# A change to a kernel

A Trainium2 kernel in raw Bass. Each change is traced through the code before it is run; then its result is given, and at the end why.

## The inputs

From the reference program:

~~~python
D_MODEL = 1024
BATCH = 1
SEQ = 2048
DEPTH = 1
DEC_BATCH = 1
DEC_SEQ = 64
PAST_LEN = 512
CHUNK = 64
N_HEADS = 8
HEAD_DIM = 64
ATTN_DIM = N_HEADS * HEAD_DIM
CONV_DIM = D_MODEL - ATTN_DIM
CONV_GROUPS = 8
CONV_W = 3
D_FF = 4 * D_MODEL
Q_BLOCK = 128
EPS = 1e-6
NEG_INF = -1e30
PROJ_DIM = 3 * ATTN_DIM + N_HEADS + 3 * CONV_DIM
kernel_name = "hymba_fox_shortconv_streaming_step"
_drawn_inputs = setup_inputs
def setup_inputs(seed: int = 0) -> dict:
    key = jax.random.key(seed)
    ks = jax.random.split(key, 24)
    f32 = jnp.float32
    nrm = lambda k, s, sc: jax.random.normal(k, s, f32) * sc
    gain = lambda k, s: 1.0 + 0.05 * jax.random.normal(k, s, f32)
    return {
        "x_prompt": nrm(ks[0], (BATCH, SEQ, D_MODEL), 1.0),
        "x_sample": nrm(ks[1], (DEC_BATCH, DEC_SEQ, D_MODEL), 1.0),
        "cache_k": nrm(ks[2], (DEPTH, DEC_BATCH, PAST_LEN, N_HEADS, HEAD_DIM), 1.0),
        "cache_v": nrm(ks[3], (DEPTH, DEC_BATCH, PAST_LEN, N_HEADS, HEAD_DIM), 1.0),
        "cache_logf": jax.nn.log_sigmoid(jax.random.uniform(ks[4], (DEPTH, DEC_BATCH, PAST_LEN, N_HEADS), f32, 1.0, 5.0)
                                          + jax.random.normal(ks[5], (DEPTH, DEC_BATCH, PAST_LEN, N_HEADS), f32)),
        "state_conv": nrm(ks[6], (DEPTH, DEC_BATCH, CONV_W - 1, CONV_DIM), 1.0),
        "g_pre_mix": gain(ks[7], (DEPTH, D_MODEL)),
        "w_in": nrm(ks[8], (DEPTH, D_MODEL, PROJ_DIM), D_MODEL ** -0.5),
        "b_f": jax.random.uniform(ks[9], (DEPTH, N_HEADS), f32, 1.0, 5.0),
        "conv_w": nrm(ks[10], (DEPTH, CONV_W, CONV_DIM), CONV_W ** -0.5),
        "g_attn_out": gain(ks[11], (DEPTH, ATTN_DIM)),
        "g_conv_out": gain(ks[12], (DEPTH, CONV_DIM)),
        "w_o": nrm(ks[13], (DEPTH, D_MODEL, D_MODEL), D_MODEL ** -0.5),
        "g_post_mix": gain(ks[14], (DEPTH, D_MODEL)),
        "g_pre_mlp": gain(ks[15], (DEPTH, D_MODEL)),
        "w_up": nrm(ks[16], (DEPTH, D_MODEL, D_FF), D_MODEL ** -0.5),
        "w_down": nrm(ks[17], (DEPTH, D_FF, D_MODEL), D_FF ** -0.5),
        "g_post_mlp": gain(ks[18], (DEPTH, D_MODEL)),
    }
def setup_inputs(seed=0):
    import zlib
    import numpy as np
    out = dict(_drawn_inputs(seed))
    spreads = {}
    factors = {}
    for name, (base, spread) in spreads.items():
        noise = np.random.default_rng([zlib.crc32(name.encode()), seed]).standard_normal(out[name].shape)
        drawn = base * np.exp(spread * noise) if base else spread * noise
        out[name] = __import__('jax').numpy.asarray(drawn.astype(out[name].dtype))
    for name, factor in factors.items():
        out[name] = (out[name] * factor).astype(out[name].dtype)
    return out
~~~

## The kernel

This version passes the check below. Parts that the changes do not touch are left out, as marked.

~~~python
import concourse.bass as bass
from concourse import mybir
from contextlib import ExitStack
import math
F32 = mybir.dt.float32
F32R = mybir.dt.float32r
ALU = mybir.AluOpType
ACT = mybir.ActivationFunctionType
AX = mybir.AxisListType
P = 128
D = 1024
SEQ = 2048
# ... lines 13 to 15 left out
HEADS = 8
HD = 64
# ... lines 18 to 24 left out
KB = D // P
# ... lines 26 to 29 left out
CJ = CD // P
# ... lines 31 to 39 left out
FIRST = [g[0] * P for g in GROUPS]
WIDE = [(ROWS if g == 2 else FIRST[g + 1]) - FIRST[g] for g in range(3)]
CW = [w // 2 for w in WIDE]
# ... lines 43 to 46 left out
W_SLOTS = 5
class Prefetch:
    def __init__(self, nc, ctx, sem):
        def region(name, size):
            base = nc.sbuf_base
            ctx.enter_context(nc.sbuf_tensor(name, [P, size // 4], F32))
# ... lines 53 to 56 left out
        at = self.rows_at
# ... lines 58 to 71 left out
        self.gains = ctx.enter_context(nc.sbuf_tensor("mix_gains", [P, KB], F32))
def load_queries_keys(sp, dr, head, q_hi, q_lo, k_hl, loaded):
    lines = bass.ds(head * HD, HD)
    for half in range(2):
# ... lines 76 to 87 left out
def project_inputs(nc, io, dr, sem, ident, pre):
    ctx = ExitStack()
    with ctx:
        def sb(name, shape, dt=F32):
            return ctx.enter_context(nc.sbuf_tensor(name, shape, dt))
# ... lines 93 to 97 left out
        w_raw = nc.alloc_sbuf_tensor_at("w_raw", [P, 2, KB, P], F32, offset=pre.tail_at)
        w_hi = sb("w_hi", [P, W_SLOTS, KB, P], F32R)
        w_lo = sb("w_lo", [P, W_SLOTS, KB, P], F32R)
# ... lines 101 to 126 left out
        before = sb("before", [P, LB, HEADS])
# ... lines 128 to 134 left out
        bank = [ctx.enter_context(nc.psum_tensor(f"proj{i}", [P, 512], F32)) for i in range(4)]
        h_bank = [ctx.enter_context(nc.psum_tensor(f"turn{i}", [P, 512], F32)) for i in range(2)]
        side = [ctx.enter_context(nc.psum_tensor(f"side{i}", [P, 512], F32)) for i in range(2)]
# ... lines 138 to 146 left out
        w_loaded = [sem(f"w_loaded{i}") for i in range(2)]
        w_hi_done, w_lo_done = sem("w_hi_done"), sem("w_lo_done")
# ... lines 149 to 167 left out
        blank = sem("blank")
# ... lines 169 to 257 left out
        def _(sp):
# ... lines 259 to 267 left out
            def store_q(g, j, n):
                done = 2 * (CJ * g + j) + n + 1
                rows, cols = slice(j * P, (j + 1) * P), slice(FIRST[g] + n * CW[g], FIRST[g] + (n + 1) * CW[g])
# ... lines 271 to 274 left out
            def store_k(g, j, n):
                done = 2 * (CJ * g + j) + n + 1
                rows, cols = slice(j * P, (j + 1) * P), slice(FIRST[g] + n * CW[g], FIRST[g] + (n + 1) * CW[g])
# ... lines 278 to 299 left out
            def store_conv(g, j):
                sp.wait_ge(conv_done, 2 * (CJ * g + j + 1))
                rows = slice(j * P, (j + 1) * P)
# ... lines 303 to 351 left out
            weights, rows = 5, 8
# ... lines 353 to 608 left out
        def _(dve):
# ... lines 610 to 615 left out
            def normalise(t):
                n = rows_of(t)
                place = x_in[0:n, t % 4, :]
# ... lines 619 to 726 left out
            def cumulate():
# ... lines 728 to 734 left out
                dve.scalar_tensor_tensor(ncum[:, :], side[SIDE_SUM % 2][:, 0:LB * HEADS], -1.0, before[:, :, :].rearrange("p a h -> p (a h)"),
                                         ALU.mult, ALU.subtract).then_inc(ncum_done, 1)
# ... lines 737 to 743 left out
            dve.tensor_tensor(wf[:, :, HEADS:], wf_raw[:, :, :], wf[:, :, 0:HEADS].bitcast(F32), ALU.subtract).then_inc(wf_done, 1)
# ... lines 745 to 807 left out
        def _(pe):
# ... lines 809 to 819 left out
            def multiply(g, p, n):
                u, i = unit(g, p, n), weight_of(g, p)
                out = take_bank(u)
                pe.wait_ge(w_lo_done, i + 1)
# ... lines 824 to 836 left out
            def value(g, i):
                u, t = unit(g, V_AT, i), GROUPS[g][i]
                out, n = take_bank(u), rows_of(t)
                pe.wait_ge(w_lo_done, WEIGHTS * g + 3 * CJ)
# ... lines 841 to 908 left out
            pe.transpose(side[0][:, 0:24], par_rows[:, :], ident[0:24, 0:24]).then_inc(side_done, 1)
            forget_rows(0)
            for g in range(3):
                for p in range(PLACES):
# ... lines 913 to 916 left out
                    if p == V_AT:
                        for i in range(len(GROUPS[g])):
                            value(g, i)
                            if i == 0 and t is not None:
# ... lines 921 to 923 left out
                    elif not (g == 0 and p < 2):
                        for n in range(2):
# ... lines 926 to 928 left out
                            if n == 0 and t is not None:
# ... lines 930 to 940 left out
            pe.transpose(out[0:4 * CJ, 0:P], tails[:, :, :].rearrange("p a j -> p (a j)"), ident[:, :]).then_inc(side_done, 1)
S_BANKS, T_BANKS, O_BANKS = 3, 3, 2
P_BUFS = 4
# ... lines 944 to 950 stand in the diff
        self.k, self.head, self.g, self.par = k, head, g, head % 2
        self.extra = g == EXTRA
        self.tiles = [QT] if self.extra else list(range(4 * g, 4 * g + 4))
        self.n = len(self.tiles)
        self.rows = slice(SEQ, ROWS) if self.extra else slice(4 * g * P, 4 * g * P + 4 * P)
        self.wide = P if self.extra else 512
        self.set = 0 if self.extra else g % 2
        self.before = None
# ... lines 959 to 961 left out
    def __init__(self, kind, group, at, tile=None, n=None, col=None, width=None, blocks=None, cols=None, turn=None, first=False, last=False):
        self.kind, self.group, self.at, self.par, self.g = kind, group, at, group.par, group.g
# ... lines 964 to 967 left out
def attention_steps():
# ... lines 969 to 972 left out
    for head in range(HEADS):
        for g in GROUP_ORDER:
            q = Group(len(groups), head, g)
            same = [p for p in groups if p.set == q.set and not (q.extra and p.head == head)]
# ... lines 977 to 983 left out
                    q.scores.append(step("S", q, tile=tile, n=n, col=col, width=width, last=n == len(pieces) - 1))
# ... lines 985 to 1001 left out
def attention_order(groups):
# ... lines 1003 to 1007 left out
    def end(engine, x):
# ... lines 1009 to 1041 left out
    while True:
        chosen = None
        for engine, kinds in FIRST_CHOICE.items():
# ... lines 1045 to 1051 left out
        if chosen is None:
            return queues
        start, engine, _, x = chosen
# ... lines 1055 to 1063 left out
def attend(nc, dr, sem, ident, pre, spent, front, block):
    ctx = ExitStack()
    with ctx:
        def sb(name, shape, dt=F32):
            return ctx.enter_context(nc.sbuf_tensor(name, shape, dt))
# ... lines 1069 to 1074 left out
        assert nc.sbuf_base == front.early_at + AXIS_BYTES
        nck = [pre.nck, sb("nck1", [P, LKEYS])]
        assert nc.sbuf_base >= front.early_end and nc.sbuf_base == front.rows_at
        sets = [sb("scores_a", [P, 4 * 1536]), sb("scores_b", [P, 4 * 2048])]
# ... lines 1079 to 1087 stand in the diff
        nmax = sb("nmax", [P, QM])
        total = sb("total", [P, QM])
        rtotal = sb("rtotal", [P, 2, 32])
        rtotal_t = sb("rtotal_t", [P, 2, 32])
        s_bank = [ctx.enter_context(nc.psum_tensor(f"s_bank{i}", [P, 512], F32)) for i in range(S_BANKS)]
        t_bank = [ctx.enter_context(nc.psum_tensor(f"t_bank{i}", [P, 512], F32)) for i in range(T_BANKS)]
        o_bank = [ctx.enter_context(nc.psum_tensor(f"o_bank{i}", [P, 512], F32)) for i in range(O_BANKS)]
        blank, recip_blank = sem("att_blank"), sem("recip_blank")
# ... lines 1096 to 1102 left out
        lo_done = sem("lo_done")
        used = sem("used")
        o_taken = sem("o_taken")
        added = sem("added")
# ... lines 1107 to 1112 stand in the diff
        final = {q.g: q for q in groups if q.head == HEADS - 1}
        last_turns = final[3].turns
        ALL_TAKEN = groups[-1].scores[-1].at + 1
        ALL_TURNED = groups[-1].turns[-1].at + 1
# ... lines 1117 to 1120 left out
            g, i = tile // 4, tile % 4
            pitch = 512 * (g + 1)
            return sets[g % 2][:, i * pitch:i * pitch + (tile + 1) * P]
        def loaded(head, first, fetched, each):
            if head == 0:
                return first[0], each
            return fetched[head % 2], each * ((head + 1) // 2)
        def sums(q):
            m = q.maxima[0].at % QM
            return slice(m, m + q.n)
        def wide(q):
            return q.rows.stop - q.rows.start
        @block.sync
        def _(sp):
            def store_scales(q):
                line = dr["rtotal"][q.head:q.head + 1, q.rows]
                pieces = line.rearrange("o (c b r) -> (o b) c r", c=q.n, r=32)
                sp.wait_ge(recip_done, q.k + 1)
                for b in range(wide(q) // (32 * q.n)):
                    sp.dma_start(pieces[b], rtotal_t[32 * b:32 * b + q.n, q.k % 2, :]).then_inc(rtotal_stored, 16)
            def load_scales(q):
                sp.wait_ge(rtotal_stored, 16 * q.stores)
                if q.k >= 2:
                    sp.wait_ge(att_done, q.k - 1)
                line = dr["rtotal"][q.head:q.head + 1, q.rows]
# ... lines 1146 to 1163 stand in the diff
            front.load_rows(sp)
            store(groups[-1])
            for q in groups[-A_BUFS:]:
                stored(q)
        @block.gpsimd
        def _(pool):
            pool.memset(q_hi[1][:, ROWS:].bitcast(F32), 0.0)
            pool.memset(q_lo[1][:, ROWS:].bitcast(F32), 0.0).then_inc(blank, 1)
            pool.memset(v_hl[1][:, QT, :].bitcast(F32), 0.0).then_inc(blank, 1)
            for s in spent:
                pool.sem_clear(s)
            def fetch(head):
                par = head % 2
                pool.wait_ge(blank, 2)
# ... lines 1178 to 1197 stand in the diff
                    pool.wait_ge(taken, S_BANKS + ALL_TAKEN)
                    front.set_ones(pool)
# ... lines 1200 to 1208 stand in the diff
        def _(act):
# ... lines 1210 to 1216 stand in the diff
                    at = tile_at(x.tile) if x.tile < QT else tile_at(QT)[:, 0:PAST + DEC]
                    act.wait_ge(nmax_done, x.at + 1)
                    act.activation(at, at, ACT.Exp, bias=nmax[:, m:m + 1], accum_out=total[:, m:m + 1]).then_inc(exp_done, 1)
                elif x.kind == "T":
                    act.wait_ge(turned, 1 + x.at + 1)
                    act.wait_ge(used, x.at + 1)
# ... lines 1223 to 1233 stand in the diff
        def _(dve):
            dve.sem_inc(taken, S_BANKS)
            dve.sem_inc(lo_done, T_BANKS)
            dve.memset(rtotal[:, :, :], 0.0).then_inc(recip_blank, 1)
            dve.wait_ge(recip_blank, 1)
            def step(x):
                q, par = x.group, x.par
                if x.kind == "S":
                    m = x.maximum.at % QM
                    if x is q.scores[0]:
                        if q.before:
                            dve.wait_ge(turned, 1 + q.before.turns[-1].at + 1)
                        if q.g == 0:
                            dve.wait_ge(*loaded(q.head, pre.nck_loaded, nck_fetched, 16))
# ... lines 1248 to 1251 left out
                    dve.tensor_tensor_reduce(out=tile_at(x.tile)[:, x.col:x.col + x.width], in0=s_bank[x.at % S_BANKS][:, 0:x.width],
                                             in1=nck[par][:, key:key + x.width], scale=1.0, scalar=4 * NEG, op0=ALU.add, op1=ALU.max,
# ... lines 1254 to 1258 left out
                else:
                    if x is last_turns[0]:
# ... lines 1261 to 1270 left out
                    dve.tensor_tensor(p_lo[:, x.at % P_BUFS, x.cols], t_bank[x.at % T_BANKS][:, x.cols], p_hi[:, x.at % P_BUFS, x.cols].bitcast(F32),
                                      ALU.subtract).then_inc(lo_done, 1)
# ... lines 1273 to 1275 left out
        def _(pe):
            pe.sem_inc(turned, 1)
            pe.sem_inc(used, P_BUFS)
            def step(x):
                q, par = x.group, x.par
                if x.kind == "S":
                    if q.g == 0 and x is q.scores[0]:
                        pe.wait_ge(*loaded(q.head, pre.qk_loaded, qk_fetched, 96))
# ... lines 1284 to 1293 left out
                elif x.kind == "T":
                    pe.wait_ge(exp_done, q.maxima[-1].at + 1)
                    pe.wait_ge(lo_done, x.at + 1)
                    bank = t_bank[x.at % T_BANKS]
# ... lines 1298 to 1305 left out
                else:
                    t, bank = x.turn, o_bank[q.k % O_BANKS]
                    pe.wait_ge(lo_done, T_BANKS + t.at + 1)
                    if x.first:
                        pe.wait_ge(*loaded(q.head, pre.v_loaded, v_fetched, 48))
                        pe.wait_ge(o_taken, q.k + 1)
                    for i, j in enumerate(x.blocks):
                        if q.extra:
                            out, at, vb = bank[:, 0:P], slice(i * P, (i + 1) * P), QT if j == CB else QT + 1 + j
                        else:
                            out, at, vb = bank[:, x.cols], x.cols, j
# ... lines 1317 to 1321 left out
        return {
            "scores_free": lambda pe: pe.wait_ge(taken, S_BANKS + ALL_TAKEN),
            "turns_free": lambda pe: pe.wait_ge(lo_done, T_BANKS + ALL_TURNED),
            "outputs_free": lambda pe: pe.wait_ge(o_taken, O_BANKS + len(groups)),
        }
AXIS_BYTES = 2 * RT * P * 4 + (ROWS + PAST) * 4
class MixFront:
    def __init__(self, nc, io, dr, sem, pre):
        self.io, self.dr, self.gains = io, dr, pre.gains
        self.end = pre.rows_at
# ... lines 1332 to 1338 stand in the diff
        self.rows_in_at = self.end
        self.a_in = self.tile("a_in", [P, 2, CJ, P])
        self.c_in = self.tile("c_in", [P, 2, CJ, P])
        self.squares = self.tile("mix_squares", [P, 2, CJ, P])
# ... lines 1343 to 1347 left out
        self.ones = self.tile("mix_ones", [P, 1])
        self.d_ac, self.r_ac = (self.tile(n, [P, 2, 2]) for n in ("d_ac", "r_ac"))
        self.early_end = self.end
        self.rows_at = self.end = self.early_at + AXIS_BYTES + LKEYS * 4
# ... lines 1352 to 1373 stand in the diff
                         allow_slow_non_contiguous=True).then_inc(self.S["gains_loaded"], 16)
    def load_first(self, sp):
        attn, conv = (self.dr[n].rearrange("(j p) r -> p j r", p=P) for n in ("attn_t", "conv_t"))
# ... lines 1377 to 1379 left out
        sp.dma_start(self.c_in[:, 1, :, :], conv[:, :, 0:P]).then_inc(self.c_loaded[1], 16)
    def load_rows(self, sp):
        sp.dma_start(self.g_post[:, :], self.io["g_post_mix"].to_broadcast([P, D])).then_inc(self.S["g_late_loaded"], 16)
# ... lines 1383 to 1397 stand in the diff
        dve.memset(self.c_in[:, 0, :, DEC:], 0.0).then_inc(self.S["blank"], 1)
        dve.memset(self.a_in[:, 0, :, DEC:], 0.0).then_inc(self.S["blank"], 1)
        dve.memset(self.x_in[DEC:, 0, :], 0.0).then_inc(self.S["blank"], 1)
# ... lines 1401 to 1404 left out
    def firsts(self, act, t, s):
        S = self.S
        if isinstance(t, int) and t == 0:
            act.wait_ge(S["blank"], 2)
# ... lines 1409 to 1411 left out
        act.activation(self.a_hi[:, s], self.a_in[:, s], ACT.Copy).then_inc(S["a_hi_done"], 1)
# ... lines 1413 to 1415 left out
        act.activation(self.c_hi[:, s], self.c_in[:, s], ACT.Copy).then_inc(S["c_hi_done"], 1)
    def sum_blocks(self, pool, t, s):
        S, q = self.S, self.squares
        if isinstance(t, int) and t == 0:
            pool.wait_ge(S["blank"], 2)
        for n, (rows, loaded) in enumerate(((self.a_in, self.a_loaded), (self.c_in, self.c_loaded))):
            pool.wait_ge(loaded[s], self.seen(t, s))
            if self.later(t, 1):
                pool.wait_ge(S["blocks_summed"], t)
            pool.tensor_tensor(q[:, n], rows[:, s], rows[:, s], ALU.mult).then_inc(S["squared"], 1)
        pool.wait_ge(S["squared"], 2 * t + 2)
        pool.tensor_tensor(q[:, :, 0:2, :], q[:, :, 0:2, :], q[:, :, 2:4, :], ALU.add).then_inc(S["halves_summed"], 1)
# ... lines 1428 to 1430 left out
        pool.tensor_tensor(self.square_sums[:, :, :], q[:, :, 0, :], q[:, :, 1, :], ALU.add).then_inc(S["blocks_summed"], 1)
    def rests(self, pool, t, s):
        S = self.S
        pool.wait_ge(S["a_hi_done"], t + 1)
        pool.tensor_tensor(self.a_lo[:, s], self.a_in[:, s], self.a_hi[:, s].bitcast(F32), ALU.subtract).then_inc(S["a_lo_done"], 1)
        pool.wait_ge(S["c_hi_done"], t + 1)
        pool.tensor_tensor(self.c_lo[:, s], self.c_in[:, s], self.c_hi[:, s].bitcast(F32), ALU.subtract).then_inc(S["c_lo_done"], 1)
def mix_rows(nc, io, dr, sem, ident, early, front, block, last_rows):
    ctx = ExitStack()
    with ctx:
        w_hi, w_lo, ones, a_in, c_in, square_sums = front.w_hi, front.w_lo, front.ones, front.a_in, front.c_in, front.square_sums
# ... lines 1442 to 1448 left out
        front.end = early.end
        junk = front.tile("junk", [P, D])
        scaled = front.tile("scaled", [P, D])
# ... lines 1452 to 1459 left out
        S, a_loaded, c_loaded, x_loaded = front.S, front.a_loaded, front.c_loaded, front.x_loaded
# ... lines 1461 to 1484 left out
        def _(sp):
            def load_ac(t, s):
# ... lines 1487 to 1490 left out
                sp.dma_start(a_in[:, s, :, 0:n], dr["attn_t"].rearrange("(j p) r -> p j r", p=P)[:, :, bass.ds(row, n)]).then_inc(a_loaded[s], 16)
# ... lines 1492 to 1511 left out
        def _(pool):
            def step(t, s):
# ... lines 1514 to 1516 left out
                if isinstance(t, int) and 11 <= t < 15:
                    for half in range(2):
                        pool.wait_ge(h2_stored[half], 96 - 32 * half)
# ... lines 1520 to 1523 left out
        def _(act):
# ... lines 1525 to 1540 left out
            def take_part(t, s):
# ... lines 1542 to 1545 left out
                act.activation(part[:, :], a_bank[:, :], ACT.Copy, scale=r_ac[:, s, 0:1]).then_inc(S["part_done"], 1)
            def back_out(t, s):
                if not isinstance(t, int) or t >= 2:
                    act.wait_ge(h2_stored[s], h2_seen(t - 2, s))
                for b in range(2):
                    act.wait_ge(S["h2_turned"], 2 * t + b + 1)
                    to = h2_hi[:, s, 4 * b:4 * b + 4]
                    act.activation(to if is_split(t) else to.bitcast(F32), h_bank[b][:, :].rearrange("p (k n) -> p k n", k=4), ACT.Copy).then_inc(S["h2_hi_done"], 1)
# ... lines 1554 to 1589 left out
        def _(dve):
            def front_variance(t, s):
                dve.wait_ge(S["rows_summed"], t + 1)
                dve.tensor_scalar(d_ac[:, s, :], q_bank[:, 0:2], 1.0 / CD, EPS, ALU.mult, ALU.add).then_inc(S["var_ac"], 1)
# ... lines 1594 to 1596 left out
            def mix(t, s):
                dve.wait_ge(S["c_mult"], t + 1)
                dve.wait_ge(S["part_done"], t + 1)
                dve.scalar_tensor_tensor(mixed[:, :], c_bank[:, :], r_ac[:, s, 1:2], part[:, :], ALU.mult, ALU.add).then_inc(S["mixed_done"], 1)
            def back_norm(t, s):
                dve.wait_ge(S["sq_m"], t + 1)
                dve.tensor_scalar(d_m[:, :], s_m[:, :], 1.0 / D, EPS, ALU.mult, ALU.add).then_inc(S["var_m"], 1)
# ... lines 1604 to 1606 left out
                dve.scalar_tensor_tensor(scaled[:, :], mixed[:, :], r_m[:, :], g_post[:, :], ALU.mult, ALU.mult).then_inc(S["scaled_done"], 1)
# ... lines 1608 to 1611 left out
                dve.tensor_tensor(x2[:, s, :], scaled[:, :], x_in[:, s, :], ALU.add).then_inc(S["x2_done"], 1)
            def back_second(t, s):
                dve.wait_ge(S["sq_2"], t + 1)
                dve.tensor_scalar(d_2[:, :], s_2[:, :], 1.0 / D, EPS, ALU.mult, ALU.add).then_inc(S["var_2"], 1)
# ... lines 1616 to 1620 left out
                dve.scalar_tensor_tensor(h2[:, :], x2[:, s, :], r_2[:, :], g_mlp[:, :], ALU.mult, ALU.mult).then_inc(S["h2_done"], 1)
            def h2_rest(t, s):
                for b in range(2):
                    dve.wait_ge(S["h2_hi_done"], 2 * t + b + 1)
                    dve.tensor_tensor(h2_lo[:, s, 4 * b:4 * b + 4], h_bank[b][:, :].rearrange("p (k n) -> p k n", k=4),
                                      h2_hi[:, s, 4 * b:4 * b + 4].bitcast(F32), ALU.subtract).then_inc(S["h2_lo_done"], 1)
            front_variance(0, 0)
            front_root(0, 0)
            dve.wait_ge(S["blank"], 3)
            dve.wait_ge(S["g_late_loaded"], 32)
# ... lines 1631 to 1646 left out
        def _(pe):
# ... lines 1648 to 1653 left out
            def multiply(bank, hi, lo, s, k0, done, halves=(0, 1)):
                for half in halves:
                    cols = slice(512 * half, 512 * half + 512)
                    for j in range(CJ):
                        for i, (a, w) in enumerate(((hi, w_hi), (hi, w_lo), (lo, w_hi))):
                            mm = pe.matmul(bank[:, cols], a[:, s, j, :], w[:, k0 + j, cols], start=(j == 0 and i == 0), stop=(j == CJ - 1 and i == 2))
# ... lines 1660 to 1673 stand in the diff
            def step(t, s):
                later = not isinstance(t, int) or t >= 1
                if is_tile(t) and later:
                    pe.wait_ge(S["part_done"], t)
# ... lines 1678 to 1704 left out
COUNT = [len(x) for x in ITEMS]
FIRST_ITEM = [sum(COUNT[:g]) for g in range(3)]
FIRST_TILE = [CHUNKS * f for f in FIRST_ITEM]
PRODUCTS = 7
ROWS_OF = [0, 5, 1, 4, 2, 6, 3]
BANK_OF = [0, 1, 2, 3, 0, 1, 2]
# ... lines 1711 to 1713 left out
H_BYTES = 2 * KH * 3 * P * 4
# ... lines 1715 to 1723 left out
class EarlyLoads:
    def __init__(self, nc, io, dr, sem):
        self.nc, self.io, self.dr = nc, io, dr
# ... lines 1727 to 1729 left out
        self.w_raw = nc.alloc_sbuf_tensor_at("m_raw_up", [P, KB, FC], F32, offset=self.base)
        self.h_at = self.end = self.base + self.w_bytes
        self.rows = []
# ... lines 1733 to 1736 left out
        self.w_loaded, self.h_loaded = sem("m_w_loaded"), [sem(f"m_first_rows{n}") for n in range(2)]
    def reuse(self, sem, front, keep):
        self.up = self.nc.alloc_sbuf_tensor_at("m_up_plain", [P, 2, 2, KB, FC], F32R, offset=front.early_at)
        self.head = self.nc.alloc_sbuf_tensor_at("m_up_head", [P, 2, KB, FC], F32R, offset=front.head_at)
        self.head_hi_done, self.w_hi_done, self.w_lo_done = sem("m_head_hi_done"), sem("m_w_hi_done"), sem("m_w_lo_done")
# ... lines 1742 to 1748 left out
    def banks(self):
        self.bank = [self.keep.enter_context(self.nc.psum_tensor(f"up_bank{i}", [P, 512], F32)) for i in range(2)]
        return self.bank
    def load_weights(self, sp):
        sp.dma_start(self.w_raw[:, :, :], self.io["w_up"].rearrange("o (k p) f -> (o p) k f", p=P)[:, :, 0:FC]).then_inc(self.w_loaded, 16)
    def load_rows(self, pool, n, part):
        h = self.rows[2 * n + part]
        rows = self.dr[("h2_hi", "h2_lo")[part]].rearrange("(k p) r -> p k r", p=P)
        if n == 0:
            pool.dma_start(h[:, :, 2 * P:], rows[:, :, SEQ:ROWS]).then_inc(self.h_loaded[0], 16)
        pool.dma_start(h[:, :, 0:2 * P], rows[:, :, 2 * n * P:2 * n * P + 2 * P]).then_inc(self.h_loaded[n], 16)
    def load_down(self, sp):
        sp.dma_start(self.dn_raw[:, :, :], self.io["w_down"].rearrange("o (f p) d -> (o p) f d", p=P)[:, 0:2, :]).then_inc(self.dn_loaded, 16)
    def load_second(self, sp):
        sp.wait_ge(self.head_lo_done, 2)
        sp.dma_start(self.w_raw[:, :, :], self.io["w_up"].rearrange("o (k p) f -> (o p) k f", p=P)[:, :, FC:2 * FC]).then_inc(self.w_loaded, 16)
    def split_down(self, act):
        act.wait_ge(self.dn_loaded, 16)
        act.activation(self.dn[0][:, :, :], self.dn_raw[:, :, :], ACT.Copy).then_inc(self.dn_hi_done, 1)
    def split_down_rest(self, dve):
        dve.wait_ge(self.dn_hi_done, 1)
        dve.tensor_tensor(self.dn[1][:, :, :], self.dn_raw[:, :, :], self.dn[0][:, :, :].bitcast(F32), ALU.subtract).then_inc(self.dn_lo_done, 1)
    def split_first(self, act):
        act.wait_ge(self.w_loaded, 16)
        for b in range(2):
            act.activation(self.head[:, 0, :, b * P:(b + 1) * P], self.w_raw[:, :, b * P:(b + 1) * P], ACT.Copy).then_inc(self.head_hi_done, 1)
    def split_rest(self, pool):
        for b in range(2):
            at = slice(b * P, (b + 1) * P)
            pool.wait_ge(self.head_hi_done, b + 1)
            pool.tensor_tensor(self.head[:, 1, :, at], self.w_raw[:, :, at], self.head[:, 0, :, at].bitcast(F32), ALU.subtract).then_inc(self.head_lo_done, 1)
# ... lines 1780 to 1787 left out
def mlp(nc, io, dr, sem, early, front):
    LAST = RT - 1
    ctx = ExitStack()
    with ctx:
# ... lines 1792 to 1797 left out
        def rows_tiles(j, at=None):
# ... lines 1799 to 1805 left out
        rows = [rows_tiles(0), rows_tiles(1)] + [rows_tiles(j, early.h_at + (j - 2) * H_BYTES) for j in (2, 3, 4)]
# ... lines 1807 to 1809 left out
        Place.at = front.early_at
# ... lines 1811 to 1824 left out
        Place.at = early.end
# ... lines 1826 to 1837 left out
        up_bank = early.bank + [ctx.enter_context(nc.psum_tensor(f"up_bank{i}", [P, 512], F32)) for i in (2, 3)]
        dn_bank = [ctx.enter_context(nc.psum_tensor(f"dn_bank{i}", [P, D], F32)) for i in range(2)]
        w_loaded, h_loaded = early.w_loaded, [sem(f"m_h_loaded{j}") for j in range(PRODUCTS)]
# ... lines 1841 to 1844 left out
        w_hi_done, w_lo_done = early.w_hi_done, early.w_lo_done
# ... lines 1846 to 1860 left out
        scaled, out_done, last_out = sem("m_scaled"), sem("m_out_done"), sem("m_last_out")
# ... lines 1862 to 2049 left out
        def _(pool):
# ... lines 2051 to 2097 left out
            def out_rows(f):
                n = item_rows(f)
                place = y[0:n, slot_of(f), :]
# ... lines 2101 to 2305 left out
        def _(dve):
# ... lines 2307 to 2318 left out
            def combine(g, i, late=(), ahead=None):
# ... lines 2320 to 2323 left out
                bank = [up_bank[b][:, 0:w] for b in BANK_OF]
# ... lines 2325 to 2363 left out
            def add(g, i, k):
                f, place = FIRST_ITEM[g] + k, y[:, k, :]
                bank = dn_bank[k % 2]
# ... lines 2367 to 2369 left out
                if is_final(g, i):
                    dve.tensor_tensor(sum_of(f), bank[:, :], place, ALU.add).then_inc(y_added, 1)
                else:
                    dve.tensor_tensor(place, bank[:, :], place, ALU.add).then_inc(y_added, 1)
            def add_first(i, o, k):
                n = first_tiles_before(i, o) + k - SUBS[o % 2][0]
                bank, place = dn_bank[(COUNT[0] * (o // 2) + k) % 2], y[:, k, :]
                dve.wait_ge(dn_done, n + 1)
                if isinstance(i, int) and i == 0 and o < 2:
                    dve.tensor_copy(place, bank[:, :]).then_inc(y_added, 1)
                elif isinstance(i, int) and i == PAIRS - 1 and o == 3:
                    dve.tensor_tensor(sum_of(k), bank[:, :], place, ALU.add).then_inc(y_added, 1)
                else:
                    dve.tensor_tensor(place, bank[:, :], place, ALU.add).then_inc(y_added, 1)
            def first_square(i, o, b):
                n, w = steps_before(i, o), SUB_COLS[o % 2]
                dve.wait_ge(first_hi_done, 2 * n + b + 1)
                dve.tensor_tensor(u[:, b, 0:w], u[:, b, 0:w], u[:, b, 0:w], ALU.mult).then_inc(first_sq_done, 1)
            def row_sums(i, cc):
# ... lines 2389 to 2394 left out
                dve.tensor_tensor(s3, a11, a21, ALU.subtract).then_inc(row_sums_done, 1)
                dve.wait_ge(row_sums_done, 4 * h + 1)
                dve.tensor_tensor(a21, a22, a21, ALU.add).then_inc(row_sums_done, 1)
                dve.tensor_tensor(s2, a22, s3, ALU.subtract).then_inc(row_sums_done, 1)
                dve.wait_ge(row_sums_done, 4 * h + 3)
                dve.tensor_tensor(s4, a12, s2, ALU.subtract).then_inc(row_sums_done, 1)
            def fold_sample():
                dve.wait_ge(rest_moved, 16)
                dve.tensor_tensor(y[0:DEC, 0, :], y[0:DEC, 0, :], x_in[1][0:DEC, :], ALU.add).then_inc(folded, 1)
            def scale(f):
                n = item_rows(f)
                place = y[0:n, slot_of(f), :]
# ... lines 2407 to 2409 left out
                dve.scalar_tensor_tensor(place, sum_of(f), rstd[0:n, f:f + 1], g_post[0:n, :], ALU.mult, ALU.mult).then_inc(scaled, 1)
# ... lines 2411 to 2456 left out
            place = y[:, slot_of(LAST), :]
            dve.wait_ge(scaled, LAST + 1)
            dve.wait_ge(x_loaded[LAST % 2], x_seen(LAST))
            dve.tensor_tensor(place, place, x_in[LAST % 2], ALU.add).then_inc(last_out, 1)
        @block.tensor
        def _(pe):
            def hidden_rows(g, j, part, k):
                return rows[j][g][:, :, part, k, :]
            def up_plain(i, o):
                x, cc = o % 2, o // 2
                n, w = steps_before(i, o), SUB_COLS[o % 2]
                if x == 0:
                    pe.wait_ge(w_lo_done, 2 * i + cc)
# ... lines 2470 to 2480 left out
            def down_plain(i, o):
# ... lines 2482 to 2488 left out
                for m, k in enumerate(range(*SUBS[x])):
                    bank = dn_bank[(COUNT[0] * cc + k) % 2]
# ... lines 2491 to 2504 left out
            def up(g, i):
                n, w = chunk(g, i), GROUP_COLS[g]
                later = not isinstance(n, int) or n >= 1
                for j in range(PRODUCTS):
                    pe.wait_ge(w_lo_done, CHUNKS - 1 + PRODUCTS * n + RANK[j] + 1)
# ... lines 2510 to 2522 left out
            def down(g, i):
# ... lines 2524 to 2526 left out
                for k, t in enumerate(ITEMS[g]):
# ... lines 2528 to 2532 left out
                    if is_first(g, i) and k < 2:
                        pe.wait_ge(scaled, FIRST_ITEM[g] - 1 + k)
                    bank = dn_bank[k % 2]
# ... lines 2536 to 2558 left out
def hymba_fox_shortconv_streaming_step_kernel(nc, io):
    def scratch(name, shape):
        return nc.dram_tensor(f"scratch_{name}", shape, F32, kind="Internal").ap()
    ctx = ExitStack()
    with ctx:
        def sem(name):
            return ctx.enter_context(nc.semaphore(name))
        ident = ctx.enter_context(nc.sbuf_tensor("ident", [P, P], F32))
        dr = {
            "q_hi": scratch("q_hi", [AD, ROWS]),
            "q_lo": scratch("q_lo", [AD, ROWS]),
            "k_hi": scratch("k_hi", [AD, ROWS + PAST]),
            "k_lo": scratch("k_lo", [AD, ROWS + PAST]),
            "v_hl": scratch("v_hl", [ROWS + PAST, HEADS, 2 * HD]),
            "conv_t": scratch("conv_t", [CD, ROWS]),
# ... lines 2574 to 2579 stand in the diff
            "h2_pairs": scratch("h2_pairs", [6 * P, 7 * QUARTER]),
            "x2": scratch("x2", [ROWS, D]),
        }
        early = EarlyLoads(nc, io, dr, sem)
# ... lines 2584 to 2599 left out
_INS = ["x_prompt", "x_sample", "cache_k", "cache_v", "cache_logf", "state_conv", "g_pre_mix", "w_in", "b_f", "conv_w",
        "g_attn_out", "g_conv_out", "w_o", "g_post_mix", "g_pre_mlp", "w_up", "w_down", "g_post_mlp"]
_OUTS = [("y_prompt", (1, SEQ, D)), ("y_sample", (1, DEC, D)),
         ("k_prompt", (1, 1, SEQ, HEADS, HD)), ("v_prompt", (1, 1, SEQ, HEADS, HD)), ("logf_prompt", (1, 1, SEQ, HEADS)),
         ("conv_prompt", (1, 1, CONV_W - 1, CD)),
         ("k_sample", (1, 1, DEC, HEADS, HD)), ("v_sample", (1, 1, DEC, HEADS, HD)), ("logf_sample", (1, 1, DEC, HEADS)),
# ... lines 2606 to 2612 left out
    arrays, io = {}, {}
# ... lines 2614 to 2616 left out
        io[name] = nc.dram_tensor(f"in_{name}", a.shape, _mybir.dt.from_np(a.dtype), kind="ExternalInput").ap()
    for name, shape in _OUTS:
        io[name] = nc.dram_tensor(f"out_{name}", shape, _mybir.dt.float32, kind="ExternalOutput").ap()
# ... lines 2620 to 2622 left out
~~~

## The check

Each version is built for the chip and then run in the instruction-level simulator with its race detector on. The run must end, and the outputs must be finite and agree with the reference within bounds. A version can fail by a data race, a semaphore race, a deadlock, NaN or inf, wrong values, a read of memory that it has not written, or a refusal by the build. The simulator fills memory that was never written with NaN and refuses most reads of bytes that still belong to an earlier tile.

## Change 1, to the kernel above

~~~diff
--- before.py
+++ after.py
@@ -944,7 +944,7 @@
 A_BUFS = 2
 EXTRA = QT // 4
 GROUP_ORDER = (0, EXTRA, 1, 2, 3)
-SPLITS = {0: (5, 6), EXTRA: (4,), 1: (7, 0, 1), 2: (2, 3)}
+W_FIRST, W_EVERY = 5, 3
 FIRST_CHOICE = {"pe": "TSV", "dve": "TS", "act": "TMO"}
 class Group:
     def __init__(self, k, head, g):
@@ -1079,9 +1079,9 @@
         v_hl = [pre.v_hl, sb("v_hl1", [P, NV, 2 * HD], F32R)]
         p_hi = sb("p_hi", [P, P_BUFS, 512], F32R)
         p_lo = sb("p_lo", [P, P_BUFS, 512], F32R)
-        o_t = sb("o_t", [P, 2, 2, 512])
-        att = sb("att", [P, A_BUFS, 512])
+        o_t = sb("o_t", [P, A_BUFS, 2, 512])
         scales = sb("att_scales", [P, 2, 512])
+        w_piece, w_piece_hi = sb("wo_piece", [P, D], F32R), sb("wo_piece_hi", [P, D], F32R)
         ident_r, mask_r = pre.ident_r, pre.mask_r
         QM = 2 * RT
         maxes = sb("maxes", [P, QM, 4])
@@ -1107,6 +1107,7 @@
         recip_made, recip_done, rtotal_stored = sem("recip_made"), sem("recip_done"), sem("rtotal_stored")
         scales_loaded = [sem(f"scales_loaded{i}") for i in range(2)]
         att_done = sem("att_done")
+        w_loaded, w_scaled, w_split, w_stored = (sem(f"wo_piece_{n}") for n in ("loaded", "scaled", "split", "stored"))
         att_stored = [sem(f"att_stored{i}") for i in range(A_BUFS)]
         groups = attention_steps()
         queues = attention_order(groups)
@@ -1146,18 +1147,31 @@
                 sp.dma_start(scales[0:HD, q.k % 2, 0:wide(q)], line.to_broadcast([HD, wide(q)])).then_inc(scales_loaded[q.k % 2], 16)
             def store(q):
                 sp.wait_ge(att_done, q.k + 1)
-                sp.dma_start(dr["attn_t"][q.head * HD:(q.head + 1) * HD, q.rows], att[0:HD, q.k % A_BUFS, 0:wide(q)]).then_inc(att_stored[q.k % A_BUFS], 16)
+                sp.dma_start(dr["attn_t"][q.head * HD:(q.head + 1) * HD, q.rows], o_t[0:HD, q.k % A_BUFS, 0, 0:wide(q)]).then_inc(att_stored[q.k % A_BUFS], 16)
             def stored(q):
                 sp.wait_ge(att_stored[q.k % A_BUFS], 16 * (q.k // A_BUFS + 1))
+            def load_piece(k):
+                sp.wait_ge(w_split, 2 * k)
+                sp.wait_ge(w_stored, 32 * k)
+                sp.dma_start(w_piece[:, :].bitcast(F32), front.piece("w_o", k)).then_inc(w_loaded, 16)
+            def store_piece(k):
+                sp.wait_ge(w_split, 2 * k + 2)
+                sp.dma_start(front.piece("w_o_hi", k), w_piece_hi[:, :].bitcast(F32)).then_inc(w_stored, 16)
+                sp.dma_start(front.piece("w_o_lo", k), w_piece[:, :].bitcast(F32)).then_inc(w_stored, 16)
             front.load_gains(sp)
             for q in groups:
-                store_scales(q)
-                load_scales(q)
                 if q is final[3]:
                     sp.wait_ge(taken, S_BANKS + ALL_TAKEN)
                     stored(final[0])
                     stored(final[EXTRA])
                     front.load_first(sp)
+                store_scales(q)
+                load_scales(q)
+                k, at = divmod(q.k - W_FIRST, W_EVERY)
+                if 0 <= k < KB and at == 0:
+                    load_piece(k)
+                if 0 <= k < KB and at == 2:
+                    store_piece(k)
                 if q.k:
                     store(groups[q.k - 1])
             sp.wait_ge(used, P_BUFS + final[2].products[-1].at + 1)
@@ -1178,20 +1192,29 @@
                 if head >= 2:
                     pool.wait_ge(used, P_BUFS + groups[GROUPS_OF * (head - 1) - 1].products[-1].at + 1)
                 if head == HEADS:
+                    pool.wait_ge(w_stored, 32 * KB)
                     front.load_weights(pool)
                     return
                 load_queries_keys(pool, dr, head, q_hi[par], q_lo[par], k_hl[par], qk_fetched[par])
                 load_decay(pool, dr, head, nck[par], nck_fetched[par])
                 load_values(pool, dr, head, v_hl[par], v_fetched[par])
             def close(q):
-                place, halves = att[0:HD, q.k % A_BUFS, 0:wide(q)], [o_t[0:HD, q.k % 2, i, 0:wide(q)] for i in range(2)]
+                place, other = (o_t[0:HD, q.k % A_BUFS, i, 0:wide(q)] for i in range(2))
                 pool.wait_ge(o_taken, O_BANKS + q.k + 1)
-                if q.k >= A_BUFS:
-                    pool.wait_ge(att_stored[q.k % A_BUFS], 16 * (q.k // A_BUFS))
-                pool.tensor_tensor(place, halves[0], halves[1], ALU.add).then_inc(added, 1)
+                pool.tensor_tensor(place, place, other, ALU.add).then_inc(added, 1)
                 pool.wait_ge(added, q.k + 1)
                 pool.wait_ge(scales_loaded[q.k % 2], 16 * (q.k // 2 + 1))
                 pool.tensor_tensor(place, place, scales[0:HD, q.k % 2, 0:wide(q)], ALU.mult).then_inc(att_done, 1)
+            def split_piece(k):
+                piece = w_piece[:, :].bitcast(F32)
+                pool.wait_ge(front.S["gains_loaded"], 32)
+                pool.wait_ge(w_loaded, 16 * (k + 1))
+                pool.tensor_scalar(piece, piece, front.gains[:, k:k + 1], None, ALU.mult).then_inc(w_scaled, 1)
+                pool.wait_ge(w_scaled, k + 1)
+                pool.wait_ge(w_stored, 32 * k)
+                pool.tensor_copy(w_piece_hi[:, :], piece).then_inc(w_split, 1)
+                pool.wait_ge(w_split, 2 * k + 1)
+                pool.tensor_tensor(w_piece[:, :], piece, w_piece_hi[:, :].bitcast(F32), ALU.subtract).then_inc(w_split, 1)
             fetch(1)
             for q in groups:
                 if q is final[3]:
@@ -1200,9 +1223,9 @@
                     front.sum_blocks(pool, 0, 0)
                     front.rests(pool, 0, 0)
                 close(q)
-                if q.head == HEADS - 1 and q.g in SPLITS:
-                    for k in SPLITS[q.g]:
-                        front.split_weights(pool, k)
+                k, at = divmod(q.k - W_FIRST, W_EVERY)
+                if 0 <= k < KB and at == 1:
+                    split_piece(k)
                 if q.g == GROUP_ORDER[-1] and q.head + 2 <= HEADS:
                     fetch(q.head + 2)
         @block.scalar
@@ -1210,7 +1233,7 @@
             act.sem_inc(o_taken, O_BANKS)
             def step(x):
                 q = x.group
-                if x is last_turns[6]:
+                if x is last_turns[13]:
                     front.firsts(act, 0, 0)
                 if x.kind == "M":
                     m = x.at % QM
@@ -1223,11 +1246,11 @@
                     act.activation(p_hi[:, x.at % P_BUFS, x.cols], t_bank[x.at % T_BANKS][:, x.cols], ACT.Copy).then_inc(hi_done, 1)
                 else:
                     act.wait_ge(used, P_BUFS + q.products[-1].at + 1)
-                    if q.k >= 2:
-                        act.wait_ge(added, q.k - 1)
+                    if q.k >= A_BUFS:
+                        act.wait_ge(att_stored[q.k % A_BUFS], 16 * (q.k // A_BUFS))
                     bank = o_bank[q.k % O_BANKS]
-                    act.activation(o_t[0:HD, q.k % 2, 0, 0:q.wide], bank[0:HD, 0:q.wide], ACT.Copy)
-                    act.activation(o_t[0:HD, q.k % 2, 1, 0:q.wide], bank[HD:P, 0:q.wide], ACT.Copy).then_inc(o_taken, 1)
+                    act.activation(o_t[0:HD, q.k % A_BUFS, 0, 0:q.wide], bank[0:HD, 0:q.wide], ACT.Copy)
+                    act.activation(o_t[0:HD, q.k % A_BUFS, 1, 0:q.wide], bank[HD:P, 0:q.wide], ACT.Copy).then_inc(o_taken, 1)
             for x in queues["act"]:
                 step(x)
         @block.vector
@@ -1332,7 +1355,6 @@
         self.nc = nc
         self.head_at = self.end
         self.w_hi = self.tile("wo_hi", [P, KB, D], F32R)
-        self.w_raw = nc.alloc_sbuf_tensor_at("wo_raw", [P, KB, D], F32, offset=self.end)
         self.w_lo_at = self.end
         self.w_lo = self.tile("wo_lo", [P, KB, D], F32R)
         self.end = self.early_at = nc.sbuf_base
@@ -1352,22 +1374,25 @@
         self.g_post = self.tile("g_post", [P, D])
         self.g_mlp = self.tile("g_mlp", [P, D])
         self.x_in = self.tile("mx_in", [P, 2, D])
-        names = """blank w_scaled w_hi_done w_lo_done gains_loaded g_late_loaded ones_done
+        names = """blank gains_loaded g_late_loaded ones_done
                    a_hi_done a_lo_done squared halves_summed blocks_summed c_hi_done c_lo_done rows_summed var_ac std_ac rstd_ac
                    a_mult c_mult part_done mixed_done sq_m var_m std_m rstd_m scaled_done x2_done sq_2 var_2 std_2 rstd_2
                    h2_done h2_turned h2_hi_done h2_lo_done""".split()
         self.S = {n: sem("mix_" + n) for n in names}
         self.a_loaded, self.c_loaded, self.x_loaded = ([sem(f"mix_{n}{i}") for i in range(2)] for n in ("a_loaded", "c_loaded", "x_loaded"))
-        self.w_loaded = [sem(f"mix_w_loaded{k}") for k in range(KB)]
-        self.n_split = 0
+        self.w_loaded = [sem(f"mix_w_loaded{half}") for half in range(2)]
     def tile(self, name, shape, dt=F32):
         t = self.nc.alloc_sbuf_tensor_at(name, shape, dt, offset=self.end)
         self.end += (math.prod(shape[1:]) * 4 + 31) // 32 * 32
         return t
-    def load_weights(self, sp):
-        view = self.io["w_o"].rearrange("o (k p) n -> (o p) k n", p=P)
-        for k in (4, 5, 6, 7, 0, 1, 2, 3):
-            sp.dma_start(self.w_raw[:, k, :], view[:, k, :]).then_inc(self.w_loaded[k], 16)
+    def piece(self, name, k):
+        whole = self.io["w_o"][0] if name == "w_o" else self.dr[name]
+        return whole[k * P:(k + 1) * P, :]
+    def load_weights(self, queue):
+        for half in (1, 0):
+            ks = slice(CJ * half, CJ * half + CJ)
+            for tile, name in ((self.w_hi, "w_o_hi"), (self.w_lo, "w_o_lo")):
+                queue.dma_start(tile[:, ks, :].bitcast(F32), self.dr[name].rearrange("(k p) n -> p k n", p=P)[:, ks, :]).then_inc(self.w_loaded[half], 16)
     def load_gains(self, sp):
         for n, name in enumerate(("g_attn_out", "g_conv_out")):
             sp.dma_start(self.gains[:, n * CJ:(n + 1) * CJ], self.io[name].rearrange("o (j p) -> (o p) j", p=P),
@@ -1383,15 +1408,6 @@
         sp.dma_start(self.x_in[0:DEC, 0, :], self.io["x_sample"][0]).then_inc(self.x_loaded[0], 16)
         sp.dma_start(self.g_mlp[:, :], self.io["g_pre_mlp"].to_broadcast([P, D])).then_inc(self.S["g_late_loaded"], 16)
         sp.dma_start(self.x_in[:, 1, :], self.io["x_prompt"][0, 0:P, :]).then_inc(self.x_loaded[1], 16)
-    def split_weights(self, pool, k):
-        pool.wait_ge(self.w_loaded[k], 16)
-        pool.wait_ge(self.S["gains_loaded"], 32)
-        pool.tensor_scalar(self.w_raw[:, k, :], self.w_raw[:, k, :], self.gains[:, k:k + 1], None, ALU.mult).then_inc(self.S["w_scaled"], 1)
-        self.n_split += 1
-        pool.wait_ge(self.S["w_scaled"], self.n_split)
-        pool.tensor_copy(self.w_hi[:, k, :], self.w_raw[:, k, :]).then_inc(self.S["w_hi_done"], 1)
-        pool.wait_ge(self.S["w_hi_done"], self.n_split)
-        pool.tensor_tensor(self.w_lo[:, k, :], self.w_raw[:, k, :], self.w_hi[:, k, :].bitcast(F32), ALU.subtract).then_inc(self.S["w_lo_done"], 1)
     def set_ones(self, pool):
         pool.memset(self.ones[:, :], 1.0).then_inc(self.S["ones_done"], 1)
     def blank_rows(self, dve):
@@ -1660,14 +1676,14 @@
                 if halves[-1] == 1:
                     mm.then_inc(done, 1)
             last_rows["scores_free"](pe)
-            pe.wait_ge(S["w_lo_done"], CJ)
+            pe.wait_ge(front.w_loaded[1], 32)
             pe.wait_ge(S["c_lo_done"], 1)
             multiply(c_bank, c_hi, c_lo, 0, CJ, S["c_mult"], (0,))
             last_rows["turns_free"](pe)
             pe.wait_ge(S["ones_done"], 1)
             sum_squares(0)
             multiply(c_bank, c_hi, c_lo, 0, CJ, S["c_mult"], (1,))
-            pe.wait_ge(S["w_lo_done"], KB)
+            pe.wait_ge(front.w_loaded[0], 32)
             pe.wait_ge(S["a_lo_done"], 1)
             multiply(a_bank, a_hi, a_lo, 0, 0, S["a_mult"])
             sum_squares(1)
@@ -2574,6 +2590,8 @@
             "ncum": scratch("ncum", [HEADS, LKEYS]),
             "attn_t": scratch("attn_t", [AD, ROWS]),
             "rtotal": scratch("rtotal", [HEADS, ROWS]),
+            "w_o_hi": scratch("w_o_hi", [D, D]),
+            "w_o_lo": scratch("w_o_lo", [D, D]),
             "h2_hi": scratch("h2_hi", [D, ROWS]),
             "h2_lo": scratch("h2_lo", [D, ROWS]),
             "h2_t": scratch("h2_t", [D, ROWS]),
~~~

### Trace

1. The hunks in order.
- `SPLITS` gives way to `W_FIRST, W_EVERY = 5, 3`.
- `att` goes, `o_t` is sized by `A_BUFS` (still 2), and `w_piece`, `w_piece_hi` ([P, D], F32R) are added.
- Four semaphores `wo_piece_*` are added.
- SP: `store` reads `o_t`; `load_piece` and `store_piece` are added; the `final[3]` block moves above `store_scales`.
- Pool: `fetch(HEADS)` waits on `w_stored`; `close` works in place in `o_t`; `split_piece` is added and replaces `split_weights` in the loop.
- ACT: `firsts` moves to `last_turns[13]`; the output copy waits on `att_stored` instead of `added`.
- `MixFront`: `w_raw` and three semaphores go; `w_loaded` has two halves; `load_weights` reads DRAM scratch.
- PE in `mix_rows` waits on `w_loaded[half]` at 32.
- Scratch `w_o_hi`, `w_o_lo` are added.

2. Space. `att` freed 2 × 512 × 4 = 4096 bytes per partition, and the pieces take 2 × 1024 × 4 = 8192. Growth is 4 KiB after the two `sbuf_base` asserts. The total cannot be formed from the printed lines. Semaphores: 4 + 2 added, 3 + 8 removed.

3. The piece schedule. There are 8 × 5 = 40 groups; head 7 has q.k = 35 (g 0), 36 (extra), 37, 38, 39 (`final[3]`). Piece k is loaded at q.k = 5 + 3k, split at 6 + 3k, stored at 7 + 3k: piece 0 at 5, 6, 7; piece 3 at 14, 15, 16; piece 7 at 26, 27, 28. For q.k < 5, `divmod` gives k < 0 and nothing is issued. All 8 pieces are covered.

4. Are the piece buffers ordered? `load_piece(k)` waits `w_split >= 2k` and `w_stored >= 32k`. SP issues `store_piece(k)` only later in its own stream, so at most 2k stores have been issued and 32k is their full count. The Trainium skill, "DMA: Bandwidth & Descriptors", warns that a shared semaphore misleads at partial counts; each wait here (32k, 32 × 8 = 256, `w_loaded` at 16(k + 1) with one load in flight) is a total. In `split_piece` the multiply waits for the load, the copy waits `w_scaled >= k + 1` and `w_stored >= 32k`, the subtract waits `w_split >= 2k + 1`. `store_piece` waits 2k + 2, after both writes. Both buffers are closed on every trip.

5. Does the schedule deadlock? SP at q.k = 7 waits `w_split >= 2`. Pool runs `split_piece(0)` after `close(6)`, which needs `scales_loaded` for group 6 (issued at SP step 6), `w_loaded` 16 (step 5) and ACT's copy for group 6. That copy waits `att_stored[0] >= 48`: stores of groups 0, 2, 4, the last issued at SP step 5. All precede step 7. SP reaches `store_piece(0)` after `store_scales(7)`, which waits `recip_done >= 8`; the reciprocal of group 7 needs its maxima on ACT. If ACT's copy for group 6 or 7 stands ahead of them, it needs stores 4 and 5, issued at steps 5 and 6. A copy for group q needs `store(q-2)` from step q-1, whose `store_scales` needs maxima of q-1, and these precede the products of q. No cycle shows. `fetch(8)` runs after `close(34)` and waits 256, reached from SP step 28.

6. `o_t` in place. ACT's write for group q waits `att_stored[q.k % 2] >= 16 * (q.k // 2)`: q.k = 2 gives 16, q.k = 39 gives 304, the 19 odd stores 1 to 37. The store followed `att_done`, which followed `added`, so the removed `added` wait is implied, including the read of half 1. The next store on that semaphore needs `att_done` for q, so it cannot fill the count early. `o_taken` is raised by the second copy; the first was covered the same way before the change, on ACT's FIFO queue with the later copy carrying the increment. `close` keeps `added >= q.k + 1` between its two operations.

7. The moved `final[3]` block. It waits `taken >= S_BANKS + ALL_TAKEN`, which needs the scores of group 39, and stores 35 and 36, issued at steps 36 and 37. `store(38)` comes later in step 39 in both versions, and scores of 39 do not wait on it by any printed line. `stored(final[EXTRA])` waits `att_stored[0] >= 304`, the full count while store 38 is unissued. `firsts` at turn 13 still follows `load_first`; the length of `last_turns` is left out.

8. What `load_weights` overwrites. `w_hi` starts at `pre.rows_at`, over prefetch memory. Before, the DMA wrote only the `w_lo` range at `fetch(8)`, and `w_hi` was first written after `close(35)`. Now both are written at `fetch(8)`, after `used` covers the products of `groups[GROUPS_OF * 7 - 1]` = group 34, the last of head 6. Parity 0 buffers (`pre.v_hl`, `pre.nck`) are last read by head 6, whose scores and products precede that count; head 7 reads parity 1. Which prefetch tensors lie under `w_hi` is left out. The scratch read follows `w_stored >= 256`, and PE waits 32 for each half's two DMAs: half 1 holds k = 4 to 7, matching `k0 = CJ`.

9. Operand legality. `w_hi` and `w_lo` are F32R and are the moving operand of `pe.matmul(bank[:, cols], a[:, s, j, :], w[:, k0 + j, cols], ...)`. Before the change their writers were `tensor_copy` and `tensor_tensor` with F32R outputs, which round. Now the only writer is `queue.dma_start(tile[:, ks, :].bitcast(F32), ...)`, a plain F32 copy into a float32r tensor. The same DMA page states that a float32r destination always casts and needs the GpSimd queue. Another of the kernel's loads of float32r operands goes to the tile under its own dtype: `pool.dma_start(h[:, :, 0:2 * P], ...)`. The old code kept a separate F32 `wo_raw` alias for the DMA. Is the bitcast form refused? F32 writes through a bitcast exist for memsets of `q_hi[1]` and `v_hl[1]`, which matmuls read; those are engine writes of zero, and the Trainium skill does not say whether an F32 DMA writer of a float32r matmul operand is refused. The values are right: `w_piece_hi` is rounded by the copy, the low part by the subtract, and the round trip moves the bytes unchanged. `w_piece` is also written as F32, but no matmul reads it. No Pool operand is in PSUM.

10. Weighing. Counts, coverage and ordering close on the printed lines. The riskiest new access is the earlier write of `w_hi` over prefetch memory, closed by `pool.wait_ge(used, P_BUFS + groups[GROUPS_OF * (head - 1) - 1].products[-1].at + 1)`. Open risks lie at build: the F32 DMA into float32r operands and the 4 KiB of growth, neither shown to fail. The version is expected to pass, with a build refusal the likeliest alternative.

Verdict before the run: it passes the check (chance of passing: 57 in 100).

### Result

The version passed the check. It also gave the right result on a Trainium2 chip.

## Why change 1 passed

A near version failed with a data race:

~~~text
RaceCondition: Serialization hazard (Pool instruction with Q7 core 4 reading SBUF partitions 64-79 then Pool instruction with Q7 core 0 reading SBUF partitions 64-79): the earlier instruction is Pool instruction #156 and engine Pool is only synchronized with Pool instructions through #155 when the current instruction issues; two Q7 cores both reading, or both writing, the same 16 SBUF partitions at the same time can corrupt data and hang the Pool engine (seen on trn2 hardware). Make the Pool engine wait for the earlier instruction's completion before it issues the current one.
Earlier instruction:
[cut]
~~~

From that version to this one (the hunks that bear on the fault; 2 others are left out):

~~~diff
--- before.py
+++ after.py
@@ -1080,7 +1080,6 @@
         p_hi = sb("p_hi", [P, P_BUFS, 512], F32R)
         p_lo = sb("p_lo", [P, P_BUFS, 512], F32R)
-        o_t = sb("o_t", [P, 2, 512])
-        att = sb("att", [P, 512])
-        scales = sb("att_scales", [P, 512])
+        o_t = sb("o_t", [P, A_BUFS, 2, 512])
+        scales = sb("att_scales", [P, 2, 512])
         w_piece, w_piece_hi = sb("wo_piece", [P, D], F32R), sb("wo_piece_hi", [P, D], F32R)
         ident_r, mask_r = pre.ident_r, pre.mask_r
@@ -1128,6 +1127,4 @@
                 return first[0], each
             return fetched[head % 2], each * ((head + 1) // 2)
-        def side(q):
-            return slice(HD * (q.k % 2), HD * (q.k % 2) + HD)
         def sums(q):
             m = q.maxima[0].at % QM
@@ -1203,12 +1200,10 @@
                 load_values(pool, dr, head, v_hl[par], v_fetched[par])
             def close(q):
-                place, halves = att[side(q), 0:wide(q)], [o_t[side(q), i, 0:wide(q)] for i in range(2)]
+                place, other = (o_t[0:HD, q.k % A_BUFS, i, 0:wide(q)] for i in range(2))
                 pool.wait_ge(o_taken, O_BANKS + q.k + 1)
-                if q.k >= A_BUFS:
-                    pool.wait_ge(att_stored[q.k % A_BUFS], 16 * (q.k // A_BUFS))
-                pool.tensor_tensor(place, halves[0], halves[1], ALU.add).then_inc(added, 1)
+                pool.tensor_tensor(place, place, other, ALU.add).then_inc(added, 1)
                 pool.wait_ge(added, q.k + 1)
                 pool.wait_ge(scales_loaded[q.k % 2], 16 * (q.k // 2 + 1))
-                pool.tensor_tensor(place, place, scales[side(q), 0:wide(q)], ALU.mult).then_inc(att_done, 1)
+                pool.tensor_tensor(place, place, scales[0:HD, q.k % 2, 0:wide(q)], ALU.mult).then_inc(att_done, 1)
             def split_piece(k):
                 piece = w_piece[:, :].bitcast(F32)
~~~

The change needed room for `w_piece` and `w_piece_hi`, and the two versions differ in how the two in-flight groups share `o_t`. This version keeps both on partitions `0:HD` and double-buffers along the free dimension: `place, other = (o_t[0:HD, q.k % A_BUFS, i, 0:wide(q)] for i in range(2))`. ACT's wait on `att_stored` protects the reuse.

The near version put odd groups on partitions 64 to 127 through `side(q)`. The message names two Pool instructions reading partitions 64-79 from different Q7 cores, core 4 and then core 0, with no wait. The pair is cut. Likely it is a 128-partition instruction, such as the subtract ending `split_piece`, followed by an odd group's add in `close`, whose waits (`o_taken`, `att_stored`) do not cover it.

The deciding rule comes from the message: two cores must not read, or write, the same 16 partitions at once. Here `close` and `split_piece` start at partition 0, so core and partitions match. The chip run was right; the near version on a chip: not run.

The trace in hindsight. Steps 4 to 6 decided it, and their counts recompute: 256, 48, 304. Step 6 closed the reuse of `o_t` but never checked the start partition of neighbouring Pool instructions, the point where the near version failed. Step 10 ranked the `w_hi` overwrite as riskiest instead. Step 8 rested on left-out lines for what lies under `w_hi`; steps 5 and 7 rested on the unprinted queue order and the length of `last_turns`. The result settles the doubts of steps 2 and 9: the 4096 extra bytes fit, and the F32 DMA through `.bitcast(F32)` into the float32r `w_hi` and `w_lo` builds and gave right values on the chip.

To carry over. When a change moves a buffer that GpSimd instructions use, check the start partition of each operand against the neighbouring GpSimd instructions.
